# A change to a kernel

A Trainium2 kernel in Tile. Each change is traced through the code before it is run; then its result is given, and at the end why.

## The inputs

From the reference program:

~~~python
D_MODEL = 2048
BATCH = 1
SEQ = 512
DEPTH = 1
CTX_LEN = 256
GRID_W = 64
HEAD_DIM = 128
ATT_W = (3 * D_MODEL) // 4
N_Q_HEADS = ATT_W // HEAD_DIM
N_KV_HEADS = 4
Q_PER_KV = N_Q_HEADS // N_KV_HEADS
KV_W = N_KV_HEADS * HEAD_DIM
FNET_W = D_MODEL // 4
N_FNET_GROUPS = 4
FNET_GROUP = FNET_W // N_FNET_GROUPS
ROPE_THETA = 10000.0
ROPE_AXIS_DIM = HEAD_DIM // 2
ROPE_NFREQ = ROPE_AXIS_DIM // 2
Q_BLOCK = 128
EPS = 1e-6
OFF_Q = 0
OFF_K = OFF_Q + ATT_W
OFF_V = OFF_K + KV_W
OFF_ZA = OFF_V + KV_W
OFF_UB = OFF_ZA + ATT_W
OFF_ZB = OFF_UB + FNET_W
OFF_GA = OFF_ZB + FNET_W
OFF_GB = OFF_GA + D_MODEL
IN_W = OFF_GB + D_MODEL
R_ZA = 0
R_UB = OFF_UB - OFF_ZA
R_ZB = OFF_ZB - OFF_ZA
R_GA = OFF_GA - OFF_ZA
R_GB = OFF_GB - OFF_ZA
kernel_name = "hybrid_gqa_fnet_gated_dit_block"
_drawn_inputs = setup_inputs
def setup_inputs(seed: int = 0) -> dict:
    key = jax.random.key(seed)
    ks = jax.random.split(key, 16)
    f32 = jnp.float32
    nrm = lambda k, shape, s: jax.random.normal(k, shape, f32) * s
    return {
        "x": nrm(ks[0], (BATCH, SEQ, D_MODEL), 1.0),
        "c": nrm(ks[1], (BATCH, D_MODEL), 1.0),
        "ctx": nrm(ks[2], (BATCH, CTX_LEN, D_MODEL), 1.0),
        "c_ctx": nrm(ks[3], (D_MODEL,), 1.0),
        "w_ada": nrm(ks[4], (DEPTH, D_MODEL, 3 * D_MODEL), D_MODEL ** -0.5),
        "b_ada": nrm(ks[5], (DEPTH, 3 * D_MODEL), 0.01),
        "norm_g": 1.0 + nrm(ks[6], (DEPTH, D_MODEL), 0.01),
        "w_in": nrm(ks[7], (DEPTH, D_MODEL, IN_W), D_MODEL ** -0.5),
        "q_norm_g": 1.0 + nrm(ks[8], (DEPTH, HEAD_DIM), 0.01),
        "k_norm_g": 1.0 + nrm(ks[9], (DEPTH, HEAD_DIM), 0.01),
        "w_proj_a": nrm(ks[10], (DEPTH, ATT_W, D_MODEL), ATT_W ** -0.5),
        "w_proj_b": nrm(ks[11], (DEPTH, FNET_W, D_MODEL), FNET_W ** -0.5),
        "w_out": nrm(ks[12], (DEPTH, D_MODEL, D_MODEL), D_MODEL ** -0.5),
        "final_g": 1.0 + nrm(ks[13], (D_MODEL,), 0.01),
    }
def setup_inputs(seed=0):
    import zlib
    import numpy as np
    out = dict(_drawn_inputs(seed))
    spreads = {}
    factors = {'ctx': 5.043,
     'b_ada': 8.0,
     'norm_g': 8.0,
     'q_norm_g': 8.0,
     'k_norm_g': 8.0,
     'final_g': 5.567}
    for name, (base, spread) in spreads.items():
        noise = np.random.default_rng([zlib.crc32(name.encode()), seed]).standard_normal(out[name].shape)
        drawn = base * np.exp(spread * noise) if base else spread * noise
        out[name] = __import__('jax').numpy.asarray(drawn.astype(out[name].dtype))
    for name, factor in factors.items():
        out[name] = (out[name] * factor).astype(out[name].dtype)
    return out
~~~

## The kernel

This version passes the check below. Parts that the changes do not touch are left out, as marked.

~~~python
from contextlib import ExitStack
import numpy as np
import concourse.bass as bass
import concourse.tile as tile
from concourse import mybir
from concourse._compat import with_exitstack
from concourse.masks import make_identity
F32 = mybir.dt.float32
F32R = mybir.dt.float32r
ACT = mybir.ActivationFunctionType
ALU = mybir.AluOpType
AX = mybir.AxisListType
PSUM = bass.MemoryType.PSUM
DRAM = bass.MemoryType.DRAM
P = 128
D = 2048
T = 512
C = 256
KK = D // P
HD = 128
NH = 12
NKV = 4
GQ = NH // NKV
NKEY = T + C
KT = NKEY // P
EPS = 1e-6
GRID = 64
THETA = 10000.0
O_Q, O_K, O_V, O_ZA, O_UB, O_ZB, O_GA, O_GB, IN_W = 0, 1536, 2048, 2560, 4096, 4608, 5120, 7168, 9216
START = [O_UB + P * i for i in range(4)] + [O_ZB + P * i for i in range(4)] + [O_Q, O_Q + P]
NS = len(START)
GROUPS = [(0, 1), (1, 1), (2, 2), (4, 4), (8, 4), (12, 4)]
RAW = 4
HL, MORE_HL = 3, 2
FORMS = ("Z5", "S2", "S3", "S4")
CHAIN = ((0, 0), (0, 1), (1, 1), (1, 0))
PRODUCTS = (("P1", "A11", 0, "a"), ("Q5", "Z5", 1, "b"), ("P2", "A12", ((1, 0),), "a"), ("Q6", "S2", 2, "b"),
            ("P7", "S3", ((0, 1), (1, 1)), "c"), ("Q3", "S4", ((1, 1),), "b"), ("Q4", "A22", 3, "c"))
ONE_GROUP = ("P1", "Q5", "P2", "Q6", "P7", "Q3", "Q4")
OUT_GROUP = ("P1", "P2", "Q5", "Q6", "P7", "Q3", "Q4")
BY_DVE_GATES, BY_DVE_OUT = (1,), ()
CHUNKS = (0, 2, 1, 3)
BRANCH_A, BRANCH_B = (0, 1, 2, 3, 4, 5), (6, 7)
def between(g, name, pc):
    f = {"P1": "Z5", "P2": "S2", "Q6": "S3", "P7": "S4"}.get(name)
    return [(f, pc - 1)] if f and g == 0 and pc in (1, 2) else []
XCH = [(0, 2), (2, 2), (4, 4), (8, 4), (12, 2), (14, 2)]
def start_pieces():
    off, r = 0, []
    for kb, nk in GROUPS:
        per = 8 // nk
        new = [(kb, nk, t, min(per, NS - t)) for t in range(0, NS, per)]
        new += [(kb + i, min(2, nk), -1, 4) for i in range(0, nk, 2)]
        for p in new:
            cols = p[1] * p[3] * P
            r.append((off, cols) + p)
            off += cols * P
    return r
@with_exitstack
def block_kernel(ctx, tc, xT, ctxT, x, c_row, w_ss, w_gate, vecs, qkg, rope, dft_c, dft_s,
                 w_start, w_kv, w_m, w_g, w_pab, w_o, final_g, out):
    nc = tc.nc
    sb = lambda name, bufs=1, side="left": ctx.enter_context(tc.tile_pool(name=name, bufs=bufs, side=side))
    def region(name, side="left", **kw):
        st = ExitStack()
        return st, st.enter_context(tc.tile_pool(name=name, bufs=1, side=side, **kw))
    const = sb("const")
    hm = sb("hm", KK)
    wp = sb("wp")
    bst, bpool = region("bpool", "right")
    q01 = bpool.tile([P, 2, T], F32, name="q01")
    rc = bpool.tile([P, C], F32, name="rc")
    dsc = ctx.enter_context(tc.tile_pool(name="dsc", bufs=1, space=DRAM))
    gs = dsc.tile([KK, P], F32, name="gs")
    yb_d = dsc.tile([2, 4, P, 2, 512], F32, name="yb_d")
    b_d = dsc.tile([2, P, 2, T], F32, name="b_d")
    at_d = dsc.tile([NH // 2, P, 2, T], F32, name="at_d")
    f_d = dsc.tile([4, P, 8, 256], F32, name="f_d")
    g_d = dsc.tile([2, 2, 4, P, 1024], F32, name="g_d")
    pss, ps = region("ps", None, space=PSUM)
    cnt = [0]
    def uid(s):
        cnt[0] += 1
        return f"{s}{cnt[0]}"
    turns = {}
    def slot(pool, shape, dt=F32):
        n = turns[pool] = turns.get(pool, -1) + 1
        return pool.tile([P] + list(shape), dt, tag=f"s{n % KK}", bufs=1, name=uid("s"))
    def hm_tile(shape, dt, name):
        return slot(hm, shape[1:], dt)
    def bank(shape=(P, 512)):
        return ps.tile(list(shape), F32, tag="b1", bufs=4, name=uid("pb"))
    def bank2():
        return ps.tile([P, 1024], F32, tag="b2", bufs=2, name=uid("pd"))
    def split_from(src, hi, lo):
        nc.scalar.activation(hi, src, ACT.Copy)
        nc.vector.tensor_tensor(lo, src, hi.bitcast(F32), op=ALU.subtract)
    todo, ahead = [], []
    chain, left = [], [0] * 4
    raw_pools, hl_pools = [(wp, RAW, "raw", RAW)], [wp] * HL
    class Piece:
        def __init__(self, key, parts, cols, n, kind="wp", stage=None, pc=0, nxt=None, dst=None):
            self.key, self.parts, self.cols, self.n, self.kind = key, parts, cols, n, kind
            self.stage, self.pc, self.nxt, self.dst = stage, pc, nxt, dst
            self.raws, self.out, self.aside = [], None, False
    def stream(key, src, *a, **k):
        todo.append(Piece(key, src if isinstance(src, list) else [src], *a, **k))
    def start_load():
        e = todo[0]
        used = [p for a in ahead for p, _ in a.raws]
        free = [p for p in raw_pools for _ in range(p[1] - used.count(p))]
        if len(e.parts) > len(free) or e.stage == 0 and (not chain or left[e.pc]):
            return False
        todo.pop(0)
        for p, src in zip(free, e.parts):
            raw = p[0].tile([P, 1024], F32, tag=p[2], bufs=p[3], name=uid("wr"))[:, : e.cols]
            nc.sync.dma_start(raw, src)
            e.raws.append((p, raw))
        if e.stage == 0:
            nc.sync.dma_start(chain[e.pc], e.first)
            left[e.pc] = 1
        ahead.append(e)
        return True
    def load_more():
        while todo and len(ahead) < 8 and start_load():
            pass
    class Halves:
        def __init__(self, parts):
            self.parts = parts
        def __getitem__(self, i):
            return self.parts[i[1]]
    def hl_tiles():
        hl_pools.append(hl_pools.pop(0))
        pool = hl_pools[-1]
        if isinstance(pool, tuple):
            return [slot_tile(p, (1024,), F32R) for p in pool]
        if isinstance(pool, int):
            return [Halves([pairs[2 * pool + k][i][:, :, 256:] for k in range(2)]) for i in range(2)]
        return [pool.tile([P, 1024], F32R, tag=t, bufs=hl_pools.count(pool), name=uid("w" + t)) for t in ("hi", "lo")]
    def split_piece(e):
        if e.out is not None or e.kind == "raw":
            return
        raws = [r for _, r in e.raws]
        src = raws.pop(0) if e.stage is None else chain[e.pc]
        for r in raws:
            nc.vector.tensor_tensor(src, src, r, op=ALU.add)
        hi, lo = e.dst() if e.dst else hl_tiles()
        if isinstance(hi, Halves):
            for k in range(2):
                split_from(src[:, 512 * k : 512 * k + 512].rearrange("p (a c) -> p a c", a=2), hi.parts[k], lo.parts[k])
        else:
            hi, lo = hi[:, : e.cols], lo[:, : e.cols]
            split_from(src, hi, lo)
        if e.nxt is not None:
            nc.gpsimd.dma_start(src, e.nxt, accum_op=ALU.add)
        if e.stage == 3:
            left[e.pc] = 0
        r = lambda t: t if isinstance(t, Halves) else t.rearrange("p (n m) -> p n m", n=e.n)
        e.out = (r(hi), r(lo))
    def get(key):
        load_more()
        turn = [e for e in ahead if not e.aside]
        assert turn[0].key == key, (turn[0].key, key)
        for e in turn[: len(hl_pools)]:
            split_piece(e)
        load_more()
        e = turn[0]
        ahead.remove(e)
        free.extend(p[0::2] for p, _ in e.raws if p in retired)
        return e.raws[0][1] if e.kind == "raw" else e.out
    def get_aside(key):
        while not any(e.key == key for e in ahead):
            assert start_load(), key
        e = next(e for e in ahead if e.key == key)
        ahead.remove(e)
        return e.raws[0][1]
    free, retired, home = [], [], {}
    def slot_tile(p, shape, dt):
        return p[0].tile([P] + list(shape), dt, tag=p[1], bufs=1, name=uid("s"))
    def take(shape, dt=F32, pool=None):
        p = next((p for p in free if p[0] is pool), free[0])
        free.remove(p)
        t = slot_tile(p, shape, dt)
        home[id(t)] = p, t
        return t
    def give(*ts):
        free.extend(home.pop(id(t))[0] for t in ts)
    def mm3(o, ah, al, bh, bl, start, stop, cont=False):
        nc.tensor.matmul(o, ah, bh, start=start, stop=False, skip_group_check=cont)
        nc.tensor.matmul(o, ah, bl, start=False, stop=False, skip_group_check=cont)
        nc.tensor.matmul(o, al, bh, start=False, stop=stop, skip_group_check=cont)
    ident = const.tile([P, P], F32, name="ident")
    make_identity(nc, ident)
    ones = const.tile([P, P], F32, name="ones")
    nc.vector.memset(ones, 1.0)
    mhalf = const.tile([P, 16], F32, name="mhalf")
    nc.vector.memset(mhalf, -0.5)
    eps_t = const.tile([P, 1], F32, name="eps_t")
    nc.vector.memset(eps_t, EPS)
    small = const.tile([P, 6 * KK], F32, name="small")
    nc.sync.dma_start(small, vecs)
    cvt, bada, ng = small[:, : 2 * KK], small[:, 2 * KK : 5 * KK], small[:, 5 * KK :]
    bsc1 = const.tile([P, KK], F32, name="bsc1")
    nc.vector.tensor_scalar(bsc1, bada[:, KK : 2 * KK], 1.0, None, op0=ALU.add)
    shift = const.tile([P, KK, 2], F32, name="shift")
    gain = const.tile([P, KK, 2], F32, name="gain")
    gcol = const.tile([P, KK], F32, name="gcol")
    gparts = const.tile([P, 2 * KK], F32, name="gparts")
    pairs = []
    hhi = [None] * KK
    hlo = [None] * KK
    for p in start_pieces():
        stream(("start", p), w_start[p[0] : p[0] + P * p[1]].rearrange("(p c) -> p c", p=P), p[1], p[2 + 1])
# ... lines 214 to 219 left out
    def stream_m(i):
        for h in range(2):
            stream(("m", i, h), w_m[i, h], 1024, 8)
# ... lines 223 to 232 left out
    def tiles():
        s_tiles.extend(take((1024,), F32R, fm) for _ in range(2))
        return s_tiles[-2:]
    def stream_product(name, g, w, by_dve):
        what = next(p[2] for p in PRODUCTS if p[0] == name)
        for pc in range(4):
            key = (name, g, pc)
            if isinstance(what, tuple):
                stream(key, [w[a, b, pc] for a, b in what], 1024, 2)
            else:
                part = lambda i: w[CHAIN[i][0], CHAIN[i][1], pc]
                stream(key, [part(what)] if what in by_dve else [], 1024, 2, stage=what, pc=pc,
                       nxt=part(what + 1) if what < 3 and what + 1 not in by_dve else None)
                todo[-1].first = part(0)
    flat = lambda v: v.rearrange("p t c -> p (t c)")
    DONE = {"P2": (0, 0), "P7": (1, 1), "Q3": (0, 1), "Q4": (1, 0)}
# ... lines 249 to 252 left out
            stream(("pab", j, pc), w_pab[j, pc], 1024, 2)
    for g in range(4):
        for name in ONE_GROUP:
            stream_product(name, g, w_g[g], BY_DVE_GATES)
            if g >= 2 and name in DONE:
                half, c = DONE[name]
                stream(("yb", half, 2 * (g % 2) + c), flat(yb_d[half, 2 * (g % 2) + c]), 1024, 2, "raw")
    S = {}
    for n, j in enumerate(CHUNKS):
        for pc in BRANCH_A:
            if n == 0:
                stream(("src", pc), flat(at_d[pc]), 1024, 2, dst=tiles)
            stream(("pab", j, pc), w_pab[j, pc], 1024, 2)
    for name in OUT_GROUP:
        stream_product(name, 4, w_o[1], BY_DVE_OUT)
        if name in DONE:
            half, c = DONE[name]
            stream(("x", half, 2 + c), flat(x[half, 2 + c]), 1024, 1, "raw")
    for name in ONE_GROUP:
        stream_product(name, 5, w_o[0], BY_DVE_OUT)
        half, c = {"P2": (0, 0), "P7": (1, 1), "Q3": (1, 0)}.get(name, (0, 0))
        if name == "Q3":
            stream(("x", 0, 1), flat(x[0, 1]), 1024, 1, "raw")
            todo.insert(len(todo) - 5, todo.pop())
        if name in ("P2", "P7", "Q3"):
            stream(("x", half, c), flat(x[half, c]), 1024, 1, "raw")
    bbst, bbpool = region("bb", "right")
    bb = bbpool.tile([P, 4, T], F32, name="bb")
    pst, ppool = region("part", "right")
    part = ppool.tile([P, NS - 2, T], F32, name="part")
    vals = ppool.tile([P, 4, T], F32, name="vals")
    pt = lambda i: part[:, i, :] if i < NS - 2 else q01[:, i - NS + 2, :]
    pa, pap = region("pa", "right")
    xt = pap.tile([P, KK, T], F32, name="xt")
    def wada_load(kb, h):
        w = pap.tile([P, 8, 256], F32, tag="wada", bufs=4, name=uid("wa"))
        (nc.gpsimd if kb > 1 else nc.sync).dma_start(w, w_ss[kb, :, 8 * h : 8 * h + 8, :])
        return w
    for a, n in XCH:
        nc.sync.dma_start(xt[:, a : a + n, :], xT[:, a : a + n, :])
    c2 = pap.tile([P, KK, 32], F32, name="c2")
    nc.vector.memset(c2, 0.0)
    rt = pap.tile([P, 1], F32, name="rt")
    ce = pap.tile([P, 2 * KK], F32, name="ce")
    nc.scalar.activation(ce, cvt, ACT.Exp, scale=-1.0)
    nc.scalar.activation(rt, ce[:, 0:1], ACT.Sqrt)
    nc.vector.tensor_scalar(ce, ce, 1.0, None, op0=ALU.add)
    nc.vector.reciprocal(ce, ce)
    nc.vector.tensor_tensor(c2[:, :, 0:2].rearrange("p k j -> p j k"),
                            cvt.rearrange("p (j k) -> p j k", j=2),
                            ce.rearrange("p (j k) -> p j k", j=2), op=ALU.mult)
    def squares(srcs, n, r, new, run=None):
        acc = bank2()
        for q in range(0, KK, 2):
            a, b = new(), new()
            for t, src in zip((a, b), srcs(q)):
                if run is None and t is b and q in (4, 8, 10):
                    nc.vector.tensor_tensor(t, src, src, op=ALU.mult)
                else:
                    nc.scalar.activation(t, src, ACT.Square)
            nc.vector.tensor_tensor(a, a, b, op=ALU.add)
            if run is None:
                nc.tensor.matmul(acc[:, :n], ones, a, start=q == 0, stop=q == KK - 2)
            elif q == 0:
                nc.vector.tensor_copy(run, a)
            else:
                nc.vector.tensor_tensor(run, run, a, op=ALU.add)
        if run is not None:
            nc.tensor.matmul(acc[:, :n], ones, run, start=True, stop=True)
        nc.scalar.activation(r, acc[:, :n], ACT.Sqrt, bias=eps_t[:, 0:1], scale=1.0 / D)
        nc.vector.reciprocal(r, r)
    wada = {(0, h): wada_load(0, h) for h in range(2)}
    while todo and len(ahead) < 3:
        start_load()
    wada.update({(1, h): wada_load(1, h) for h in range(2)})
    def make_h(hi, lo, src, rr, kb, j, pool, n):
        tmp = pool.tile([P, n], F32, tag="htmp", bufs=2, name=uid("ht"))
        nc.vector.scalar_tensor_tensor(tmp, src, gain[:, kb, j : j + 1], rr, op0=ALU.mult, op1=ALU.mult)
        nc.scalar.activation(hi, tmp, ACT.Identity, bias=shift[:, kb, j : j + 1])
        nc.vector.scalar_tensor_tensor(lo, tmp, shift[:, kb, j : j + 1], hi.bitcast(F32),
                                       op0=ALU.add, op1=ALU.subtract)
    def matvec(acc, pieces):
        kk = 0
        for w in pieces:
            for k in range(w.shape[1]):
                j = kk % 4
                nc.tensor.matmul(acc[32 * j : 32 * j + 32, :256], c2[:, kk, :], w[:, k, :],
                                 start=kk < 4, stop=kk >= KK - 4)
                kk += 1
    def columns(acc, kb):
        o = pap.tile([P, 256], F32, tag="ada_o", bufs=2, name=uid("ado"))
        nc.scalar.copy(o, acc[:, :256])
        sp = acc[:, 512:768]
        for i in range(2):
            nc.tensor.transpose(sp[:, P * i : P * i + P], o[:, P * i : P * i + P], ident)
        if kb == 0:
            warm(5, o)
        r = pap.tile([P, 2, 2], F32, tag="ada_r", bufs=2, name=uid("adr"))
        nc.vector.tensor_reduce(r, sp.rearrange("p (h g r) -> p h r g", h=2, g=4)[:, :, 0:2, :], axis=AX.X, op=ALU.add)
        return r
    def warm(n, src):
        for _ in range(n):
            nc.tensor.matmul(wacc[:, :256], ones, src, start=True, stop=True)
    def start_work():
        ends = {kb + nk for kb, nk in GROUPS}
        begins = {kb for kb, nk in GROUPS}
        def keep(dst, acc, first):
            if first:
                nc.scalar.copy(dst, acc)
            else:
                nc.vector.tensor_tensor(dst, acc, dst, op=ALU.add)
        vacc = None
        for p in start_pieces():
            kb, nk, t, nt = p[2:]
            wh, wl = get(("start", p))
            if t >= 0:
                for i in range(nt):
                    acc = bank()
                    c = slice(P * i, P * i + P)
                    for k in range(nk):
                        mm3(acc, wh[:, k, c], wl[:, k, c], hhi[kb + k], hlo[kb + k], k == 0, k == nk - 1)
                    keep(pt(t + i), acc, kb == 0)
                    yield 3 * nk
            else:
                if kb in begins:
                    vacc = [bank() for _ in range(4)]
                for i in range(4):
                    c = slice(P * i, P * i + P)
                    for k in range(nk):
                        mm3(vacc[i], hhi[kb + k][:, c], hlo[kb + k][:, c], wh[:, k, :], wl[:, k, :],
                            kb in begins and k == 0, kb + nk in ends and k == nk - 1)
                    if kb + nk in ends:
                        keep(vals[:, i, :], vacc[i], kb == 0)
                    yield 3 * nk
    def modulation(kb):
        acc = bank2()
        matvec(acc, pieces := [wada.pop((kb, h), None) or wada_load(kb, h) for h in range(2)])
        if kb == 0:
            warm(3, pieces[1][:, 7, :])
        sp = columns(acc, kb)
        nc.vector.tensor_scalar(shift[:, kb, :], sp[:, 0, :], bada[:, kb : kb + 1], None, op0=ALU.add)
        nc.vector.tensor_scalar(gain[:, kb, :], sp[:, 1, :], bsc1[:, kb : kb + 1], ng[:, kb : kb + 1],
                                op0=ALU.add, op1=ALU.mult)
    wacc = bank()
    rx = pap.tile([P, T], F32, name="rx")
    squares(lambda q: (xt[:, q, :], xt[:, q + 1, :]), T, rx, lambda: hm_tile([P, 2, T], F32, name=uid("sq"))[:, 0, :])
    modulation(0)
    work = start_work()
    done = 0
    for kb in range(KK):
        if kb:
            modulation(kb)
        if kb % 2 == 0:
            pairs.append([hm_tile([P, 2, T], F32R, name=uid(n)) for n in ("hh", "hl")])
        hhi[kb], hlo[kb] = (t[:, kb % 2, :] for t in pairs[-1])
        make_h(hhi[kb], hlo[kb], xt[:, kb, :], rx, kb, 0, pap, T)
        full = max([k + n for k, n in GROUPS if k + n <= kb] or [0])
        owed = 42 * full
        lim = min(owed, done + 48)
        while done < lim:
            done += next(work)
    pa.close()
    for _ in work:
        pass
    hX, lX = (lambda k: hhi[k]), (lambda k: hlo[k])
    def silu_into(dst, z, tmp_pool):
        e = tmp_pool.tile([P, T], F32, tag="sil", bufs=1, name=uid("e"))
        nc.scalar.activation(e, z, ACT.Tanh, scale=0.5)
        nc.vector.scalar_tensor_tensor(dst, e, 1.0, z, op0=ALU.add, op1=ALU.mult)
    def mtile(i, acc):
        for h in range(2):
            wh, wl = get(("m", i, h))
            for k in range(8):
                kk = 8 * h + k
                mm3(acc, wh[:, k, :], wl[:, k, :], hhi[kk], hlo[kk], kk == 0, kk == KK - 1)
                yield
    fn, fnp = region("fn")
    uh = fnp.tile([P, 4, T], F32R, name="uh")
    ul = fnp.tile([P, 4, T], F32R, name="ul")
    fch = fnp.tile([P, 2, 256], F32R, name="fch")
    fsq = fnp.tile([P, 2, 2, 2, T], F32R, name="fsq")
    def halves(g):
        u2 = fnp.tile([P, T], F32, tag="u2", bufs=2, name=uid("u2"))
        nc.vector.tensor_tensor(u2[:, :256], part[:, g, :256], part[:, g, 256:], op=ALU.add)
        nc.vector.tensor_tensor(u2[:, 256:], part[:, g, :256], part[:, g, 256:], op=ALU.subtract)
        split_from(u2, uh[:, g, :], ul[:, g, :])
    halves(0)
    for q in range(2):
        split_from(get(("dfts", q)).rearrange("p (m n) -> p m n", m=2), fsq[:, 0, q], fsq[:, 1, q])
    raw = get(("dftc", 0))
    split_from(raw, fch[:, 0, :], fch[:, 1, :])
    for g in range(1, 4):
        halves(g)
    AH = {}
    def channels(g):
        ah = fnp.tile([P, 4, 256], F32R, tag="ah", bufs=2, name=uid("ah"))
        al = fnp.tile([P, 4, 256], F32R, tag="al", bufs=2, name=uid("al"))
        for m2 in range(2):
            acc = bank()
            for i in range(2):
                mt = 2 * m2 + i
                s = slice(mt * P, (mt + 1) * P)
                mm3(acc[:, 256 * i : 256 * i + 256], uh[:, g, s], ul[:, g, s], fch[:, 0, :], fch[:, 1, :], True, True)
            split_from(acc.rearrange("p (i n) -> p i n", i=2), ah[:, 2 * m2 : 2 * m2 + 2, :], al[:, 2 * m2 : 2 * m2 + 2, :])
        AH[g] = ah, al
    def positions(g):
        ah, al = AH.pop(g)
        acc = bank()
        for e in range(2):
            o = acc[:, 256 * e : 256 * e + 256]
            n = slice(256 * e, 256 * e + 256)
            for a in range(2):
                c = slice(128 * a, 128 * a + 128)
                for r in range(2):
                    mm3(o, ah[:, 2 * e + r, c], al[:, 2 * e + r, c], fsq[:, 0, a, r, n], fsq[:, 1, a, r, n],
                        a == 0 and r == 0, a == 1 and r == 1)
        alt = lambda v: v.rearrange("p (s e) -> p e s", e=2)
        nc.vector.scalar_tensor_tensor(alt(bb[:, g, :]), acc.rearrange("p (e s) -> p e s", e=2), 1.0 / 256.0,
                                       alt(part[:, 4 + g, :]), op0=ALU.mult, op1=ALU.mult)
    crs, crp = region("cr", "right")
    def ct_load(q):
        ct = crp.tile([P, 2, C], F32, tag="ct", bufs=2, name=uid("ct"))
        nc.sync.dma_start(ct, ctxT[:, q : q + 2, :])
        return ct[:, 0, :], ct[:, 1, :]
    def gate_b(g):
        z = part[:, 4 + g, :]
        e = fnp.tile([P, T], F32, tag="sil", bufs=2, name=uid("e"))
        nc.scalar.activation(e, z, ACT.Sigmoid)
        nc.vector.tensor_tensor(z, z, e, op=ALU.mult)
# ... lines 482 to 488 left out
    squares(ct_load, C, rc, lambda: crp.tile([P, C], F32, tag="sq", bufs=4, name=uid("sq")),
            crp.tile([P, C], F32, name="run"))
    crs.close()
    fn.close()
    for i in range(2):
        nc.gpsimd.dma_start(b_d[i], bb[:, 2 * i : 2 * i + 2, :])
    kvs, kvp = region("kvp")
    kvh = kvp.tile([P, NKV, 2, NKEY], F32R, name="kvh")
    kvl = kvp.tile([P, NKV, 2, NKEY], F32R, name="kvl")
    for t in range(4):
        s = slice(t * P, (t + 1) * P)
        split_from(vals[:, t, :].rearrange("p (h d) -> p h d", h=4), kvh[:, :, 1, s], kvl[:, :, 1, s])
    pst.close()
    bbst.close()
    cp, cpp = region("cp", "right")
    hch = cpp.tile([P, KK, C], F32R, name="hch")
    hcl = cpp.tile([P, KK, C], F32R, name="hcl")
    kr, krp = region("kr")
    ropek = krp.tile([P, 2, 4, HD], F32, name="ropek")
    gt = krp.tile([P, 2, HD], F32, name="gt")
# ... lines 509 to 512 left out
    def context_rows(kb):
        ct = cpp.tile([P, 2, C], F32, tag="ct", bufs=2, name=uid("ct"))
        nc.sync.dma_start(ct, ctxT[:, kb : kb + 2, :])
        for i in range(2):
            make_h(hch[:, kb + i, :], hcl[:, kb + i, :], ct[:, i, :], rc, kb + i, 1, cpp, C)
    def head_rstd(src, pool):
        sq = pool.tile([P, 4, HD], F32, tag="sq", bufs=1, name=uid("sq"))
        nc.scalar.activation(sq, src, ACT.Square)
        ss = pool.tile([P, 4], F32, tag="ss", bufs=2, name=uid("ss"))
        nc.vector.tensor_reduce(ss, sq, axis=AX.X, op=ALU.add)
        nc.gpsimd.tensor_scalar(ss, ss, 1.0 / HD, EPS, op0=ALU.mult, op1=ALU.add)
        nc.gpsimd.tensor_tensor(ss, ss, mhalf[:, 0:4], op=ALU.pow)
        return ss
    def key_rows(acc, t):
        rr = head_rstd(acc, krp)
        kn = krp.tile([P, 4, HD], F32, tag="kn", bufs=1, name=uid("kn"))
        if t < 4:
            cosb = ropek[:, 0, t, None, :].broadcast_to([P, 4, HD])
            nc.vector.tensor_tensor(kn, acc, cosb, op=ALU.mult)
            t2 = krp.tile([P, 4, HD], F32, tag="sq", bufs=1, name=uid("t2"))
            r5 = lambda v: v.rearrange("p h (a f j) -> p h a f j", a=2, f=2)
            for f in range(2):
                sinb = ropek[:, 1, t, None, :].broadcast_to([P, 4, HD])
                nc.vector.tensor_tensor(r5(t2)[:, :, :, f, :], r5(acc)[:, :, :, 1 - f, :],
                                        r5(sinb)[:, :, :, f, :], op=ALU.mult)
            nc.vector.tensor_tensor(kn, kn, t2, op=ALU.add)
        else:
            nc.vector.tensor_tensor(kn, acc, gt[:, None, 0, :].broadcast_to([P, 4, HD]), op=ALU.mult)
        nc.vector.tensor_tensor(kn, kn, rr[:, :, None].broadcast_to([P, 4, HD]), op=ALU.mult)
        return kn
    def key_turn(kn, t):
        s = slice(t * P, (t + 1) * P)
        tp = bank()
        for h in range(4):
            nc.tensor.transpose(tp[:, h * P : (h + 1) * P], kn[:, h, :], ident)
        split_from(tp.rearrange("p (h d) -> p h d", h=4), kvh[:, :, 0, s], kvl[:, :, 0, s])
    keys, kn = [], None
    for which, half in ((0, 0), (0, 1), (1, 1)):
        toks = range(3 * half, 3 * half + 3) if which == 0 else (4, 5)
        b = bank2()
        accs = [b[:, :512], b[:, 512:], bank()]
        for pc in range(8):
            wh, wl = get(("kv", which, half, pc))
            if half == 0:
                context_rows(2 * pc)
            for k in range(2):
                kk = 2 * pc + k
                for a, t in zip(accs, toks):
                    s = slice(t * P, (t + 1) * P) if t < 4 else slice((t - 4) * P, (t - 3) * P)
                    xh, xl = (hhi[kk][:, s], hlo[kk][:, s]) if t < 4 else (hch[:, kk, s], hcl[:, kk, s])
                    mm3(a, xh, xl, wh[:, k, :], wl[:, k, :], kk == 0, kk == KK - 1)
            if keys and pc in (1, 3, 5):
                a, t = keys.pop(0)
                key_turn(kn, t)
                if keys:
                    kn = key_rows(*keys[0])
        for a, t in zip(accs, toks):
            a = a.rearrange("p (h d) -> p h d", h=4)
            s = slice(t * P, (t + 1) * P)
            if which == 1:
                split_from(a, kvh[:, :, 1, s], kvl[:, :, 1, s])
            else:
                keys.append((a, t))
        if keys:
# ... lines 577 to 580 left out
    ropeq = atp.tile([P, 2, 4, HD], F32, name="ropeq")
    gq = atp.tile([P, 2, HD], F32, tag="sq", bufs=1, name="gq")
# ... lines 583 to 587 left out
    def silu_of_row(half):
        row = atp.tile([P, 1024], F32, tag="crow", bufs=1, name=uid("crow"))
        nc.scalar.dma_start(row, c_row[:, 1024 * half : 1024 * half + 1024].broadcast_to([P, 1024]))
        for i in range(2):
            r = row[:, T * i : T * i + T]
            e = atp.tile([P, T], F32, tag="hs", bufs=2, name=uid("cs"))
            nc.scalar.activation(e, r, ACT.Tanh, scale=0.5)
            nc.vector.scalar_tensor_tensor(r, e, 1.0, r, op0=ALU.add, op1=ALU.mult)
        return row
    def gate_piece(q, row, w):
        nc.vector.scalar_tensor_tensor(w, w, 0.5, row, op0=ALU.mult, op1=ALU.mult, accum_out=gparts[:, q : q + 1])
# ... lines 599 to 601 left out
    def q_first(h, qe):
        tp = bank()
        for t in range(4):
            nc.tensor.transpose(tp[:, t * P : (t + 1) * P], qe[:, t * P : (t + 1) * P], ident)
        v = tp.rearrange("p (t d) -> p t d", t=4)
        rr = head_rstd(v, atp)
        qn = atp.tile([P, 4, HD], F32, tag="qn", bufs=1, name=uid("qn"))
        nc.vector.tensor_tensor(qn, v, ropeq[:, 0], op=ALU.mult)
        t2 = atp.tile([P, 4, HD], F32, tag="sq", bufs=1, name=uid("t2"))
        r4 = lambda w: w.rearrange("p t (a f j) -> p (t a) f j", a=2, f=2)
        nc.vector.tensor_tensor(r4(t2), r4(v)[:, :, ::-1, :], r4(ropeq[:, 1]), op=ALU.mult)
        nc.vector.tensor_tensor(qn, qn, t2, op=ALU.add)
        nc.vector.tensor_tensor(qn, qn, rr[:, :, None].broadcast_to([P, 4, HD]), op=ALU.mult)
        later.append([14, lambda: q_second(h, qn)])
    def q_second(h, qn):
        tq = bank()
        for t in range(4):
            nc.tensor.transpose(tq[:, t * P : (t + 1) * P], qn[:, t, :], ident)
        qh = atp.tile([P, T], F32R, tag="qh", bufs=2, name=uid("qh"))
        ql = atp.tile([P, T], F32R, tag="ql", bufs=2, name=uid("ql"))
        split_from(tq, qh, ql)
        qs[h] = qh, ql
    def q_done(h, acc):
        qe = atp.tile([P, T], F32, tag="qn", bufs=1, name=uid("qe"))
        nc.scalar.copy(qe, acc)
        later.append([4, lambda: q_first(h, qe)])
    def z_done(h, acc):
        z = atp.tile([P, T], F32, tag="z", bufs=2, name=uid("z"))
        silu_into(z, acc, atp)
        zs[h] = z
    def pair(tag):
        return ps2.tile([P, 2, 512], F32, tag=tag, bufs=2, name=uid(tag))
    forms = {"A11": [(hhi[j][:, :256], hlo[j][:, :256]) for j in range(8)],
             "A12": [(hhi[j + 8][:, :256], hlo[j + 8][:, :256]) for j in range(8)],
             "A22": [(hhi[j + 8][:, 256:], hlo[j + 8][:, 256:]) for j in range(8)]}
    jobs = []
    def job():
        if jobs:
            jobs.pop(0)()
    class Banks:
        def __init__(self):
            self.b = [pair("y") for _ in range(2)]
        def __getitem__(self, i):
            return self.b[i[1]][i[0], 0, i[2]]
    class Group:
        def __init__(self, g, forms, new, done, tags, last=None):
            self.g, self.forms, self.new, self.done, self.tags, self.last = g, forms, new, done, tags, last
            self.acc, self.V = {}, None
        def mm(self, a, form, j, t, w, start, stop, cont=False):
            s = slice(t * P, (t + 1) * P)
            ah, al = self.forms[form][j]
            mm3(a[:, t, :], ah[:, s], al[:, s], w[0][:, j % 2, :], w[1][:, j % 2, :],
                start, stop, cont)
        def run(self, name):
            form, which = next((f, c) for n, f, _, c in PRODUCTS if n == name)
            start = which not in self.acc
            if start:
                self.acc[which] = Banks() if self.last and which == "c" else pair(self.tags[which])
            a = self.acc[which]
            if name == "Q4" and self.last:
                return self.finish(a, form)
            for pc in range(4):
                w = get((name, self.g, pc))
                for k in range(2):
                    for t in range(2):
                        self.mm(a, form, 2 * pc + k, t, w, start and pc == 0 and k == 0,
                                pc == 3 and k == 1, cont=not start)
                for f, h in between(self.g, name, pc):
                    self.forms[f][4 * h : 4 * h + 4] = split_form(whole.pop((f, h)), fm)
                job()
            sub = lambda o, x, y: nc.vector.tensor_tensor(o, x, y, op=ALU.subtract)
            if name == "P1":
                self.X = self.new()
                nc.scalar.copy(self.X, a)
            elif name == "Q5":
                self.Y = self.new()
                nc.scalar.copy(self.Y, a)
            elif name == "P2":
                self.done(0, 0, a, None)
            elif name == "Q6":
                self.V = self.new()
                sub(self.V, a, self.X)
                sub(self.Y, self.V, self.Y)
            elif name == "P7" and self.last:
                for t in range(2):
                    sub(self.V[:, t, :], self.V[:, t, :], a[:, t, :])
                self.done(1, 1, self.V, self.V)
            elif name == "P7":
                sub(self.V, self.V, a)
                self.done(1, 1, self.V, self.V)
            elif name == "Q3":
                if not self.last:
                    sub(self.X, a, self.X)
                self.done(0, 1, a if self.last else self.X, self.X)
            elif name == "Q4":
                sub(self.Y, a, self.Y)
                self.done(1, 0, self.Y, self.Y)
        def finish(self, a, form):
            w = []
            for t in range(2):
                for j in range(8):
                    if len(w) <= j // 2:
                        w.append(get(("Q4", self.g, j // 2)))
                        job()
                        job()
                    self.mm(a, form, j, t, w[j // 2], False, j == 7, cont=True)
                self.last(self.Y, a, t)
    def gate_done(half, c, v, t):
        t = new_ev() if t is None else t
        g = group.g
        nc.scalar.activation(t, v, ACT.Sigmoid)
        if g >= 2:
            yb = get(("yb", half, 2 * (g % 2) + c))
            nc.vector.tensor_tensor(flat(t), flat(t), yb, op=ALU.mult)
        nc.scalar.dma_start(g_d[g // 2, half, 2 * (g % 2) + c], t.rearrange("p t c -> p (t c)"))
    def filler():
        for i in fills:
            acc = bank()
            yield from mtile(i, acc)
            if i < 10:
                q_done(i + 2, acc)
            else:
                z_done(i - 10, acc)
        bsl = []
# ... lines 726 to 731 left out
        for j in CHUNKS:
            w = [get(("pab", j, pc)) for pc in BRANCH_B]
            for t in range(4):
                if t % 2 == 0:
                    y = new_yb()
                acc = bank()
                a, s = t // 2, slice((t % 2) * P, (t % 2) * P + P)
                for k in range(4):
                    hi, lo = bsl[k]
                    mm3(acc, hi[:, a, s], lo[:, a, s], w[k // 2][0][:, k % 2, :], w[k // 2][1][:, k % 2, :], k == 0, k == 3)
                    if k < 3:
                        yield
                nc.scalar.copy(y[:, t % 2, :], acc)
                if t % 2 == 1:
                    nc.scalar.dma_start(yb_d[a, j], y)
                yield
    new_yb = lambda: atp.tile([P, 2, T], F32, tag="y2", bufs=1, name=uid("yb"))
    fl = filler()
    def fill(n):
        for _ in range(n):
            next(fl, None)
            for e in later:
                e[0] -= 1
            while later and later[0][0] <= 0:
                later.pop(0)[1]()
    q_first(0, q01[:, 0, :])
    acc = bank()
    for n, _ in enumerate(mtile(10, acc)):
        pass
# ... lines 761 to 766 left out
    def form_row(j):
        hs = []
        for kb in (j, j + 8):
            t = atp.tile([P, T], F32, tag="hs", bufs=2, name=uid("hs"))
            nc.vector.tensor_tensor(t, hhi[kb].bitcast(F32), hlo[kb].bitcast(F32), op=ALU.add)
            hs.append(t)
        a11, a21, a12, a22 = hs[0][:, :256], hs[0][:, 256:], hs[1][:, :256], hs[1][:, 256:]
        f = atp.tile([P, 4, 256], F32, tag="f4", bufs=1, name=uid("f4"))
        nc.vector.tensor_tensor(f[:, 0, :], a21, a22, op=ALU.subtract)
        nc.vector.tensor_tensor(f[:, 2, :], a11, a21, op=ALU.subtract)
        nc.vector.tensor_tensor(f[:, 1, :], f[:, 2, :], a22, op=ALU.add)
        nc.vector.tensor_tensor(f[:, 3, :], a12, f[:, 1, :], op=ALU.subtract)
        nc.gpsimd.dma_start(f_d[:, :, j, :].rearrange("f p c -> p f c"), f)
    ats, probs, pts = {}, {}, {}
    NSTEP = 4 * NH
    def scores(i):
# ... lines 783 to 789 left out
        mx = atp.tile([P, 4], F32, tag="mx", bufs=2, name=uid("mx"))
        nc.vector.tensor_reduce(mx[:, 0:1], sc[:, :NKEY], axis=AX.X, op=ALU.max, negate=True)
        p = atp.tile([P, NKEY], F32, tag="p", bufs=2, name=uid("p"))
# ... lines 793 to 796 left out
    def turn(i):
        p = probs.pop(i)
        tp = bank2()
        for k in range(KT):
            nc.tensor.transpose(tp[:, k * P : (k + 1) * P], p[:, k * P : (k + 1) * P], ident)
        if i % 2 == 0:
            pts[i // 2] = (atp.tile([P, KT, 256], F32R, tag="pth", bufs=1, name=uid("pth")),
                           atp.tile([P, KT, 256], F32R, tag="ptl", bufs=1, name=uid("ptl")))
        a, b = pts[i // 2]
        c = slice((i % 2) * P, (i % 2) * P + P)
        split_from(tp[:, :NKEY].rearrange("p (k q) -> p k q", k=KT), a[:, :, c], b[:, :, c])
    def values(half):
# ... lines 809 to 815 left out
        if half % 2 == 0:
            ats[h] = atp.tile([P, T], F32, tag="at", bufs=2, name=uid("at"))
# ... lines 818 to 847 left out
    rp = ctx.enter_context(tc.tile_pool(name="rp", bufs=1, reuse_waits="tile"))
    chain += [rp.tile([P, 1024], F32, name=f"R{pc}") for pc in range(4)]
    raw_pools.append((rp, 2, "raw", 2))
    fm = ctx.enter_context(tc.tile_pool(name="fm", bufs=1, reuse_waits="tile"))
    evs, evp = region("evp", "right", reuse_waits="tile")
    raw_pools.append((evp, 2, "raw", 2))
    new_ev = lambda: evp.tile([P, 2, 512], F32, tag="ev", bufs=4, name=uid("ev"))
    new_yb = new_ev
    rows4 = lambda hi, lo: [(hi[:, j, :], lo[:, j, :]) for j in range(4)]
    def split_form(src, pool):
        hi, lo = slot(pool, (4, 256), F32R), slot(pool, (4, 256), F32R)
        split_from(src, hi, lo)
        return rows4(hi, lo)
# ... lines 861 to 866 left out
    def load_form(i):
        for h in range(2):
            if (i, h) == (3, 1):
                whole[FORMS[i], h] = new_ev().rearrange("p t (j c) -> p (t j) c", j=2)
            nc.gpsimd.dma_start(whole[FORMS[i], h], f_d[i, :, 4 * h : 4 * h + 4, :])
# ... lines 872 to 874 left out
    ps2 = ctx.enter_context(tc.tile_pool(name="ps2", bufs=1, space=PSUM, reuse_waits="tile"))
# ... lines 876 to 889 left out
    gp = ctx.enter_context(tc.tile_pool(name="gp", bufs=1, side="right", reuse_waits="tile"))
    free += [(p, f"s{i}") for p, n in ((gp, 6), (hm, KK)) for i in range(n)]
    def load_gate(which, half, j):
        t = take((2, 512), pool=gp)
        nc.gpsimd.dma_start(t, g_d[which, half, j].rearrange("p (t c) -> p t c", t=2))
        return t
    raws, merged, mf, comb = {}, {}, {n: [None] * 8 for n in ("A11", "A12", "A22") + FORMS}, {}
    held = {}
    def turn_merged(j, i, tag):
        tp = pair(tag)
        for b in range(2):
            for t in range(4):
                c = slice((2 * i + b) * P, (2 * i + b + 1) * P)
                nc.tensor.transpose(tp[:, b, t * P : (t + 1) * P], merged[j, t // 2][:, t % 2, c], ident)
        if i == 0:
            raws[j] = [take((4, 256)) for _ in range(2)]
        else:
            give(merged[j, 0], merged[j, 1])
        for h in range(2):
            nc.scalar.copy(raws[j][h][:, 2 * i : 2 * i + 2, :], tp[:, :, 256 * h : 256 * h + 256])
# ... lines 910 to 924 left out
        src = {"A11": a11, "S3": a11, "S2": a11, "Z5": a21, "A12": a12, "S4": a12, "A22": a22}[name]
# ... lines 926 to 930 left out
    def form_job(name, h):
        return lambda: form(name, h)
# ... lines 933 to 973 left out
    def load_rows(g):
        for l, src in ((gates, gs.rearrange("(o k) p -> o (k p)", o=1)), (fgs, final_g)):
            l[g] = take((2, 512))
            nc.scalar.dma_start(l[g], src[:, 1024 * g : 1024 * g + 1024].broadcast_to([P, 1024]))
    row = lambda l, j: l[j // 2][:, j % 2, None, :].broadcast_to([P, 2, 512])
    ssq = const.tile([P, 4, 5], F32, name="ssq")
# ... lines 980 to 982 left out
    def squares_of(v, t, i):
        nc.scalar.activation(squared[:, : v.shape[-1]], v, ACT.Square, accum_out=ssq[:, t, i : i + 1])
    def finish_chunk(half, j):
        t = o[half, j]
        for i in range(2):
            squares_of(t[:, i, :], 2 * half + i, j)
        nc.vector.tensor_tensor(t, t, row(fgs, j), op=ALU.mult)
    def prepare(t, half, j):
        o[half, j] = t
        nc.vector.tensor_tensor(t, t, row(gates, j), op=ALU.mult)
        nc.vector.tensor_tensor(t, get_x(half, j), t, op=ALU.subtract)
# ... lines 994 to 1004 left out
        nc.vector.tensor_tensor(t, v, row(gates, j), op=ALU.mult)
# ... lines 1006 to 1008 left out
    def get_x(half, j):
        return get(("x", half, j)).rearrange("p (t c) -> p t c", t=2)
    def rms(t):
        r = const.tile([P, 2], F32, tag="r", bufs=4, name=uid("r"))
        nc.vector.tensor_reduce(r[:, 0:1], ssq[:, t, :], axis=AX.X, op=ALU.add)
        nc.scalar.activation(r[:, 1:2], r[:, 0:1], ACT.Sqrt, bias=eps_t[:, 0:1], scale=1.0 / D)
        nc.vector.reciprocal(r[:, 1:2], r[:, 1:2])
        return r[:, 1:2]
    def store(t, j, q=None):
        (q or nc.sync).dma_start(out[t * P : (t + 1) * P, 512 * j : 512 * j + 512], o[t // 2, j][:, t % 2, :])
    def scale_early(t):
        r = rms(t)
        for j in (2, 3, 0, 1):
            v = o[0, j][:, t, :]
            if j == 1:
                nc.vector.scalar_tensor_tensor(v, v, r, fgs[0][:, 1, :], op0=ALU.mult, op1=ALU.mult)
            elif j == 2:
                nc.vector.tensor_scalar(v, v, r, None, op0=ALU.mult)
            else:
                nc.scalar.mul(v, v, r)
            store(t, j)
# ... lines 1030 to 1049 left out
    def free_form(name):
        for h in range(2):
            give(*held.pop((name, h)))
    more = (free.pop(0), free.pop(0))
# ... lines 1054 to 1065 left out
        free_form(next(f for n, f, _, _ in PRODUCTS if n == name))
# ... lines 1067 to 1086 left out
def _layout(x, c, ctx, c_ctx, w_ada, b_ada, norm_g, w_in, q_norm_g, k_norm_g, w_proj_a, w_proj_b, w_out, final_g):
    A = lambda v: np.ascontiguousarray(v)
# ... lines 1089 to 1117 left out
    def chunks(w):
        w = w.reshape(8, 2, P, -1, 512).transpose(3, 0, 2, 1, 4)
        return w.reshape(w.shape[0], 8, P, 1024)
# ... lines 1121 to 1127 left out
def kernel(**inputs):
    import concourse.bacc as bacc
    from concourse.bass_utils import run_bass_kernel_spmd
    arrays = _layout(**inputs)
    nc = bacc.Bacc("TRN2", target_bir_lowering=False, num_devices=1, dynamic_dma_scratch_size=4096)
    aps = {k: nc.dram_tensor(f"in_{k}", v.shape, mybir.dt.from_np(v.dtype), kind="ExternalInput").ap()
           for k, v in arrays.items()}
    out = nc.dram_tensor("out_y", (T, D), F32, kind="ExternalOutput").ap()
    with tile.TileContext(nc) as tc:
        block_kernel(tc, **aps, out=out)
    r = run_bass_kernel_spmd(nc, [{f"in_{k}": v for k, v in arrays.items()}], core_ids=[0])
    return r.results[0]["out_y"].reshape(1, T, D)
~~~

## The check

Each version is built for the chip and then run in the instruction-level simulator with its race detector on. The run must end, and the outputs must be finite and agree with the reference within bounds. A version can fail by a data race, a semaphore race, a deadlock, NaN or inf, wrong values, a read of memory that it has not written, or a refusal by the build. The simulator fills memory that was never written with NaN and refuses most reads of bytes that still belong to an earlier tile. Tile gives a tile its slot at its first write; tiles of one tag take their slots in the order in which the code first writes them, while other ready work may be reordered; a deadlock over slots is found when the kernel is built.

## Change 1, to the kernel above

~~~diff
--- before.py
+++ after.py
@@ -44,7 +44,7 @@
 def between(g, name, pc):
     f = {"P1": "Z5", "P2": "S2", "Q6": "S3", "P7": "S4"}.get(name)
     return [(f, pc - 1)] if f and g == 0 and pc in (1, 2) else []
-XCH = [(0, 2), (2, 2), (4, 4), (8, 4), (12, 2), (14, 2)]
+XCH = [(0, 2), (2, 4), (6, 4), (10, 4), (14, 1), (15, 1)]
 def start_pieces():
     off, r = 0, []
     for kb, nk in GROUPS:
@@ -286,45 +286,64 @@
     xt = pap.tile([P, KK, T], F32, name="xt")
     def wada_load(kb, h):
         w = pap.tile([P, 8, 256], F32, tag="wada", bufs=4, name=uid("wa"))
-        (nc.gpsimd if kb > 1 else nc.sync).dma_start(w, w_ss[kb, :, 8 * h : 8 * h + 8, :])
+        (nc.gpsimd if kb > 2 else nc.sync).dma_start(w, w_ss[kb, :, 8 * h : 8 * h + 8, :])
         return w
+    wada = {(0, h): wada_load(0, h) for h in range(2)}
     for a, n in XCH:
         nc.sync.dma_start(xt[:, a : a + n, :], xT[:, a : a + n, :])
+    while todo and len(ahead) < 3:
+        start_load()
+    wada.update({(1, h): wada_load(1, h) for h in range(2)})
+    start_load()
+    wada.update({(2, h): wada_load(2, h) for h in range(2)})
     c2 = pap.tile([P, KK, 32], F32, name="c2")
     nc.vector.memset(c2, 0.0)
     rt = pap.tile([P, 1], F32, name="rt")
+    ex = pap.tile([P, 2 * KK], F32, name="ex")
     ce = pap.tile([P, 2 * KK], F32, name="ce")
-    nc.scalar.activation(ce, cvt, ACT.Exp, scale=-1.0)
-    nc.scalar.activation(rt, ce[:, 0:1], ACT.Sqrt)
-    nc.vector.tensor_scalar(ce, ce, 1.0, None, op0=ALU.add)
+    nc.scalar.activation(ex, cvt, ACT.Exp, scale=-1.0)
+    nc.scalar.activation(rt, ex[:, 0:1], ACT.Sqrt)
+    nc.vector.tensor_scalar(ce, ex, 1.0, None, op0=ALU.add)
     nc.vector.reciprocal(ce, ce)
     nc.vector.tensor_tensor(c2[:, :, 0:2].rearrange("p k j -> p j k"),
                             cvt.rearrange("p (j k) -> p j k", j=2),
                             ce.rearrange("p (j k) -> p j k", j=2), op=ALU.mult)
-    def squares(srcs, n, r, new, run=None):
+    def squares(srcs, n, r, new, run):
         acc = bank2()
         for q in range(0, KK, 2):
             a, b = new(), new()
             for t, src in zip((a, b), srcs(q)):
-                if run is None and t is b and q in (4, 8, 10):
-                    nc.vector.tensor_tensor(t, src, src, op=ALU.mult)
-                else:
-                    nc.scalar.activation(t, src, ACT.Square)
+                nc.scalar.activation(t, src, ACT.Square)
             nc.vector.tensor_tensor(a, a, b, op=ALU.add)
-            if run is None:
-                nc.tensor.matmul(acc[:, :n], ones, a, start=q == 0, stop=q == KK - 2)
-            elif q == 0:
+            if q == 0:
                 nc.vector.tensor_copy(run, a)
             else:
                 nc.vector.tensor_tensor(run, run, a, op=ALU.add)
-        if run is not None:
-            nc.tensor.matmul(acc[:, :n], ones, run, start=True, stop=True)
+        nc.tensor.matmul(acc[:, :n], ones, run, start=True, stop=True)
         nc.scalar.activation(r, acc[:, :n], ACT.Sqrt, bias=eps_t[:, 0:1], scale=1.0 / D)
         nc.vector.reciprocal(r, r)
-    wada = {(0, h): wada_load(0, h) for h in range(2)}
-    while todo and len(ahead) < 3:
-        start_load()
-    wada.update({(1, h): wada_load(1, h) for h in range(2)})
+    def token_norms(rx):
+        acc = bank()
+        for kb in range(KK):
+            sq = hm_tile([P, 2, T], F32, name=uid("sq"))[:, 0, :]
+            if kb % 3 == 2 or kb == KK - 2:
+                nc.vector.tensor_tensor(sq, xt[:, kb, :], xt[:, kb, :], op=ALU.mult)
+            else:
+                nc.scalar.activation(sq, xt[:, kb, :], ACT.Square)
+            for t in range(4):
+                nc.tensor.matmul(acc[32 * t : 32 * t + 32, :P], ones[:, :32], sq[:, t * P : t * P + P],
+                                 start=kb == 0, stop=kb == KK - 1)
+            if kb < KK - 2:
+                warm(1, sq[:, :256])
+        r = pap.tile([P, P], F32, name="rt4")
+        nc.scalar.activation(r, acc[:, :P], ACT.Sqrt, bias=eps_t[:, 0:1], scale=1.0 / D)
+        nc.vector.reciprocal(r, r)
+        acc = bank()
+        for t in range(4):
+            s = slice(32 * t, 32 * t + 1)
+            nc.tensor.matmul(acc[:, t * P : t * P + P], ones[s, :], r[s, :], start=True, stop=True)
+        nc.scalar.copy(rx, acc)
+        return acc
     def make_h(hi, lo, src, rr, kb, j, pool, n):
         tmp = pool.tile([P, n], F32, tag="htmp", bufs=2, name=uid("ht"))
         nc.vector.scalar_tensor_tensor(tmp, src, gain[:, kb, j : j + 1], rr, op0=ALU.mult, op1=ALU.mult)
@@ -395,8 +414,8 @@
                                 op0=ALU.add, op1=ALU.mult)
     wacc = bank()
     rx = pap.tile([P, T], F32, name="rx")
-    squares(lambda q: (xt[:, q, :], xt[:, q + 1, :]), T, rx, lambda: hm_tile([P, 2, T], F32, name=uid("sq"))[:, 0, :])
     modulation(0)
+    rx0 = token_norms(rx)
     work = start_work()
     done = 0
     for kb in range(KK):
@@ -405,7 +424,7 @@
         if kb % 2 == 0:
             pairs.append([hm_tile([P, 2, T], F32R, name=uid(n)) for n in ("hh", "hl")])
         hhi[kb], hlo[kb] = (t[:, kb % 2, :] for t in pairs[-1])
-        make_h(hhi[kb], hlo[kb], xt[:, kb, :], rx, kb, 0, pap, T)
+        make_h(hhi[kb], hlo[kb], xt[:, kb, :], rx if kb else rx0, kb, 0, pap, T)
         full = max([k + n for k, n in GROUPS if k + n <= kb] or [0])
         owed = 42 * full
         lim = min(owed, done + 48)
~~~

### Trace

1. Hunks, in order.
 - `XCH` becomes `[(0, 2), (2, 4), (6, 4), (10, 4), (14, 1), (15, 1)]`. It touches the slices of `xt`.
 - The `wada` loads for kb 0 move above the `xt` loads. The pair for kb 2 is added on `nc.sync`, and one more `start_load()` is made. This touches tag `wada` (4 slots) and tag `raw` (4 slots).
 - `ex` (128 B a partition) splits the exponential from `ce`.
 - `squares` loses its form without `run`.
 - `token_norms` is new. It uses two tiles of tag `b1`, 16 `hm` slots, `rt4` (512 B) and `wacc`.
 - `modulation(0)` now precedes the norms, and `make_h` for kb 0 takes `rx0`, a PSUM tile.

2. `XCH` coverage: 0–1, 2–5, 6–9, 10–13, 14, 15. All 16 rows of `xt` are written once, each before its square reads it. Closed.

3. `wada` slots: (0,0), (0,1), (1,0) and (1,1) fill four slots. (2,0) must take the slot of (0,0), and (2,1) that of (0,1). Can the sync queue block something that this slot needs?
 - The readers of (0,h) are `matvec` of `modulation(0)` and `warm(3, pieces[1][:, 7, :])`.
 - They need `c2`, which comes from `small`, loaded far earlier on sync, and `wacc`.
 - Nothing they need is issued on sync after (2,0), since all of `xt` and four raw pieces come before it.
 - For kb 2 `wada.pop((2, h), None)` returns the preloaded tiles, and kb 3 allocates (3,0) next, on gpsimd, in the slot of (1,0).
 - The tag order is the code order. No cycle.

4. Raw pieces: `while todo and len(ahead) < 3` starts three, and the extra call starts the fourth. `RAW = 4` leaves one free place at that call, and each start piece has one part with `stage` None, so the call succeeds. The later `get` finds the same first key. Closed.

5. `ex`: `nc.scalar.activation(ex, cvt, ACT.Exp, scale=-1.0)` writes it. The Sqrt into `rt` and `tensor_scalar(ce, ex, 1.0, ...)` read it, and `reciprocal` then works on `ce`. The arithmetic is unchanged.

6. `squares`: the printed remaining call passes `crp.tile([P, C], F32, name="run")` as the fifth argument. `run` is copied at q = 0, added for q = 2..14, and then summed by one matmul. Closed.

7. `hm` turns: the old call took two tiles in each of eight trips, 16 in all. `token_norms` takes one in each of 16. The count `n % KK` therefore stands where it did, and `hh`/`hl` of kb 0 reuse s0 and s1 after their matmuls.

8. Space at this phase, in bytes a partition.
 - `hm` 65536. `wp` 16384 + 24576 = 40960. Printed `const` about 2200. `bpool` 5120. `bb` 8192, `part` 16384, `vals` 8192.
 - `pap` before: 32768 + 32768 + 2048 + 32 + 128 + 2048 + 4096 + 2048 + 64 = 76000. After: 76640.
 - The total is about 223224. From 229376 the kernel's own `dynamic_dma_scratch_size=4096` leaves 225280. About 2000 bytes remain on the printed lines. Omitted lines could add some, but nothing printed exceeds the limit.

9. `token_norms`, first part, for kb = 0, 7, 15.
 - kb 0: ScalarE squares `xt[:, 0, :]` into `sq`, all 512 columns. kb 7: 7 % 3 = 1, ScalarE again. kb 15: 15 % 3 = 0, ScalarE. kb 2, 5, 8, 11 and 14 go to VectorE.
 - Four matmuls write `acc[32 * t : 32 * t + 32, :P]` from `ones[:, :32]` and `sq[:, t * P : t * P + P]`. K = 128, M = 32, N = 128.
 - Does `start=kb == 0` of t = 1 clear the sum of t = 0? The Trainium skill's PSUM page gives the zero region as the bank times the quadrants written. Each t owns one quadrant, so no.
 - These are column tiles of one row span, on disjoint partitions. The same bank is allowed for them.
 - `warm(1, sq[:, :256])` writes `wacc`, another bank, from written columns.

10. The read `acc[:, :P]` covers 128 partitions, all written. `r` on row 32t holds the reciprocal rms of tokens 128t to 128t + 127. The values are right.

11. `token_norms`, second part: `nc.tensor.matmul(acc[:, t * P : t * P + P], ones[s, :], r[s, :], start=True, stop=True)` with `s = slice(32 * t, 32 * t + 1)`.
 - t = 0: operands at partition 0, row tile (0, 0), output columns 0–127 on partitions 0–127.
 - t = 1: operands at partition 32, row tile (32, 0), columns 128–255 on the same 128 partitions.
 - t = 2: partition 64, columns 256–383. t = 3: partition 96, columns 384–511.
 - The start partitions 0/32/64/96 are legal row positions, and a base of 96 agrees with its tile.
 - The four outputs share one 2 KiB bank and all four quadrants. Each `start=True` clears written bits but keeps data, and nothing accumulates later, so the bits do no harm.

12. Does anything order these four writes? They are consecutive on TensorE with different row groups and no wait between them.
 - The TensorE page says that tiles in distinct row groups run concurrently, with starts about 4 ns apart. Each streams 128 columns, so the streams overlap almost entirely.
 - The PSUM page says that different row tiles may not access one bank at the same time, that the hardware does not arbitrate, and that such writes raise `PSUM_COLLISION` from 4 fp32 columns up. Here there are 128.
 - Tile gives two TensorE instructions queue order only, and that does not suffice across row tiles. One `bank()` tile is used for all four, so no semaphore or separate bank comes between them.
 - The suspicion stands: it is a PSUM bank conflict, present on every schedule.

13. `rx0`: ScalarE copies `acc` to `rx`, and VectorE reads it in `make_h` for kb 0 with `xt` and the gain pointer in SBUF. That is one PSUM tensor input, which is legal. Tile serializes the two engines on the bank.

14. Tag `b1` holds 4. In code order come `wacc`, the sums and `rx0`, and then the accumulators of `start_work`. `wacc` is last used by the warms, and `rx0` by `make_h` of kb 0 and the copy. All of these come before `vacc` needs four banks, so no slot cycle arises.

15. Weighing: loads, slots, values and lifetimes close. The single fault followed to an end is step 12, four unordered row-tile writes into one bank × quadrant. The remaining doubt is whether the check's detector sees overlap between matmuls of one queue; if it does not, the values are right and the version would pass. The forecast is a PSUM bank conflict at the broadcast matmuls.

Verdict before the run: it fails with a data race (chance of passing: 32 in 100).

### Result

The version failed with a data race.

~~~text
PsumBankConflict: PSUM bank conflict (core 0): PE WRITE(pb48_297) and the earlier PE WRITE(pb48_297) both use PSUM bank 2, partitions 0-31, and nothing orders them: the earlier instruction is PE instruction #105 and engine PE is only synchronized with PE instructions through #104. PSUM collision: two Tensor Engine matmuls from different row tiles (stationary operands at SBUF partitions 0 and 32, tiling mode 32x128) write the same PSUM bank quadrant (partitions 0-127 and 0-127) without ordering. The PE array runs different row tiles of one tiling mode concurrently; on trn2 this is NRT error 1004 (PSUM_COLLISION) at 4 or more fp32 columns per matmul and silently wrong sums at 1-2 columns.
Prior Instruction I-298 :  PE Matmult wait:S[DVE_49]>=19 out=[dt.float32@pb48_297_set:[[512, 128], [1, 128]]] in=[dt.float32@rt4_294_set:[[128, 1], [1, 128]], dt.float32@ones_85_set:[[128, 1], [1, 128]]] start_tensor_calc=True stop_tensor_calc=True tile_size=(32, 128) tile_position=(0, 0) 
Current Instruction I-299 :  PE Matmult out=[dt.float32@pb48_297_set+128:[[512, 128], [1, 128]]] in=[dt.float32@rt4_294_set+4096:[[128, 1], [1, 128]], dt.float32@ones_85_set+4096:[[128, 1], [1, 128]]] start_tensor_calc=True stop_tensor_calc=True tile_size=(32, 128) tile_position=(32, 0) 
~~~

## Trying a fix

Step 12 found it. `pb48_297`, in PSUM bank 2, is the second `acc` of `token_norms`. I-298 is t = 0 at `tile_position=(0, 0)`, and I-299 is t = 1 at `(32, 0)`, writing from column 128. The repair takes all four blocks out of separate row tiles.

~~~diff
--- before.py
+++ after.py
@@ -339,8 +339,10 @@
         nc.scalar.activation(r, acc[:, :P], ACT.Sqrt, bias=eps_t[:, 0:1], scale=1.0 / D)
         nc.vector.reciprocal(r, r)
-        acc = bank()
+        nc.vector.memset(rx, 0.0)
         for t in range(4):
             s = slice(32 * t, 32 * t + 1)
-            nc.tensor.matmul(acc[:, t * P : t * P + P], ones[s, :], r[s, :], start=True, stop=True)
+            nc.vector.tensor_copy(rx[s, t * P : t * P + P], r[s, :])
+        acc = bank()
+        nc.tensor.matmul(acc, ones, rx, start=True, stop=True)
         nc.scalar.copy(rx, acc)
         return acc
~~~

One matmul with K = 128 and 512 columns replaces four row tiles. Each column of `rx` has one nonzero row, so the sum over partitions is that reciprocal. `rx` serves as scratch before its final copy, so no byte or slot is added, and Tile orders that copy after the matmul. The earlier four-matmul groups are column tiles only. The main doubt is a later fault from the preloads or `rx0` that the first error hid; it weighs little. Chance of passing: 88 in 100.

The patched version passed the check.

The pass confirms that one matmul over all 128 partitions leaves no pair of row tiles to collide, and that the preloads and `rx0` hid no second fault in the check; the patched version was not run on a chip. The patch cures the fault. It gives up the four separate broadcast matmuls for one memset, four row copies and one matmul on `rx`, and keeps every other line of the change.

## Why change 1 failed

The rule comes from the Trainium skill (PSUM and TensorE pages): matmuls in different row tiles run concurrently and may not access one PSUM bank together, and neither disjoint columns nor queue order separates them. Before the change the sum and its broadcast came from matmuls with the whole `ones` as an operand, which use all 128 rows of the array. A chip would be harmed: the PSUM page measured error 1004 at 4 or more fp32 columns, and these have 128; this kernel was not run on one.

The trace in hindsight. Step 12 decided it, with step 11's row positions 0, 32, 64 and 96. Recounted, step 8's 223224 bytes and step 7's 16 `hm` turns hold. The result settles step 15's doubt: the detector does report two matmuls of one queue when they write one PSUM bank and quadrant from different row tiles of one tiling mode and nothing orders them. Step 8 left room for omitted lines; the failing version was built and its run reached the conflict, so space did not stop it. The patched version adds no tile and passed with the loads, the slots and `rx0` as the change left them, which bears out steps 3, 4, 13 and 14.

To carry over. When a change adds matmuls whose operands start at different partitions among 0, 32, 64 and 96 and whose contraction is at most 64, so that they fall in different row tiles, check that no two of those row tiles of one tiling mode write the same PSUM bank and quadrant without a wait or an explicit drain between them: disjoint columns and queue order do not protect them.
